# A change to a kernel

A Trainium2 kernel in raw Bass. Each change is traced through the code before it is run; then its result is given, and at the end why.

## The inputs

From the reference program:

~~~python
D_MODEL = 1024
BATCH = 1
SEQ = 256
DEPTH = 2
CHUNK = 64
SB_BLOCK = 128
EPS = 1e-6
GLA_HEADS = 4
GLA_HEAD_K = 64
GLA_HEAD_V = 128
GLA_DK = GLA_HEADS * GLA_HEAD_K
GLA_DV = GLA_HEADS * GLA_HEAD_V
GLA_GATE_RANK = 16
GLA_GATE_NORMALIZER = 16.0
SB_HEADS = 8
SB_HEAD_DIM = 64
SB_D = SB_HEADS * SB_HEAD_DIM
MIX_WIDTH = GLA_DV + SB_D
IN_WIDTH = 2 * GLA_DK + 2 * GLA_DV + GLA_GATE_RANK + 3 * SB_D
CONV_WIDTH = 31
D_FF = -(-8 * D_MODEL // (3 * 256)) * 256
N_EVEN = (DEPTH + 1) // 2
N_ODD = DEPTH // 2
DEPTH_2 = 1
GRID_W = 64
CTX_LEN = 256
MLA_HEADS = 4
MLA_Q_LORA = 256
MLA_KV_LORA = 128
MLA_NOPE = 128
MLA_ROPE = 64
MLA_V = 128
MLA_WIDTH = MLA_HEADS * MLA_V
ROPE_BASE = 10000.0
ATTN_BLOCK = 128
HG_HEADS = 4
HG_K = 128
HG_V = 64
HG_WIDTH = HG_HEADS * HG_V
HG_CHUNK = 64
FN_GROUPS = 4
FN_GROUP_DIM = 64
FN_WIDTH = FN_GROUPS * FN_GROUP_DIM
MIX_WIDTH_2 = MLA_WIDTH + HG_WIDTH + FN_WIDTH
FFN_HIDDEN = -(-8 * D_MODEL // (3 * 256)) * 256
O_CQ = 0
def setup_inputs(seed=0):
    out = dict(first_inputs(seed))
    for name, value in second_inputs(seed + 1).items():
        if name != "x":
            out[name + "_2"] = value
    return out
def setup_inputs(seed=0):
    import zlib
    import numpy as np
    out = dict(_drawn_inputs(seed))
    spreads = {}
    factors = {'hy_sb_q_norm': 4.834,
     'hy_sb_k_norm': 5.265,
     'cv_b_pw1': 5.537,
     'cv_b_dw': 2.832,
     'cv_ln_b': 5.964,
     'cv_b_pw2': 3.645,
     'ctx_2': 3.852,
     'b_mod_2': 2.721,
     'norm1_g_2': 8.0,
     'norm2_g_2': 16.706,
     'q_norm_g_2': 8.0,
     'kv_norm_g_2': 8.0,
     'hg_norm_g_2': 8.0}
    for name, (base, spread) in spreads.items():
        noise = np.random.default_rng([zlib.crc32(name.encode()), seed]).standard_normal(out[name].shape)
        drawn = base * np.exp(spread * noise) if base else spread * noise
        out[name] = __import__('jax').numpy.asarray(drawn.astype(out[name].dtype))
    for name, factor in factors.items():
        out[name] = (out[name] * factor).astype(out[name].dtype)
    return out
~~~

## The kernel

This version passes the check below. Parts that the changes do not touch are left out, as marked.

~~~python
from contextlib import ExitStack
import numpy as np
P = 128
D, T, KT = 1024, 256, 8
FT = 22
BLK = 16
UNIT = BLK * P
SLOTS, RAW_SLOTS = 3, 2
CHUNK = 64
TAPS = 31
ON_DVE = 1
TAPS_BY = (0, 3, 6, 11, 16, 21, 26, 31)
EPS = 1e-6
N_IN1, N_OUT, N_PW1, N_IN2 = 12, 4, 8, 11
N_FFN = 33
# ... lines 16 to 19 left out
U_FFN = [U_OUT1 + N_OUT, 0, 0]
# ... lines 21 to 25 left out
U_FFN[2] = U_OUT2 + N_OUT
UNITS = U_FFN[2] + N_FFN
PAR = {}
# ... lines 29 to 35 stand in the diff
N_PAR = _at
N_PAR0 = 8 + 8 * 16
CST = {"ones": (0, 128), "blk": (128, 128), "ident": (256, 128), "diag": (384, 32)}
# ... lines 39 to 49 left out
def program(nc, A):
# ... lines 51 to 54 left out
    with ExitStack() as ctx:
        sems = {}
        def S(name):
            if name not in sems:
                sems[name] = ctx.enter_context(nc.semaphore(name))
            return sems[name]
        base = -(-nc.sbuf_base // 64) * 64
        def at(name, kib, cols, dt=F32, parts=P):
            return nc.alloc_sbuf_tensor_at(name, [parts, cols], dt, offset=base + int(kib * 1024))
        raw = at("raw", 0, RAW_SLOTS * UNIT)[:, :].rearrange("p (s n) -> p s n", s=RAW_SLOTS)
        w_hi = at("w_hi", 16, SLOTS * UNIT, F32R)[:, :].rearrange("p (s n) -> p s n", s=SLOTS)
        w_lo = at("w_lo", 40, SLOTS * UNIT, F32R)[:, :].rearrange("p (s n) -> p s n", s=SLOTS)
        X = at("X", 64, KT * T)[:, :].rearrange("p (k t) -> p k t", k=KT)
        a_hi = at("a_hi", 72, KT * 2 * T, F32R)[:, :].rearrange("p (k s t) -> p k s t", k=KT, s=2)
        a_lo = at("a_lo", 88, KT * 2 * T, F32R)[:, :].rearrange("p (k s t) -> p k s t", k=KT, s=2)
        SQ = at("SQ", 104, KT * T)[:, :].rearrange("p (k t) -> p k t", k=KT)
        HN = at("HN", 112, KT * T)[:, :].rearrange("p (k t) -> p k t", k=KT)
        h_hi = at("h_hi", 120, 4 * T, F32R)[:, :].rearrange("p (j f t) -> p j f t", j=2, f=2)
        h_lo = at("h_lo", 124, 4 * T, F32R)[:, :].rearrange("p (j f t) -> p j f t", j=2, f=2)
        RSK = at("RSK", 136.875, 2)[:, :]
        SG = at("SG", 128, 2 * T)[:, :].rearrange("p (f t) -> p f t", f=2)
        HF = at("HF", 130, 2 * T)[:, :].rearrange("p (f t) -> p f t", f=2)
        RS = at("RS", 132, T)[:, :]
# ... lines 78 to 80 left out
        zero = at("zero", 138.625, 512, BF16)[:, :]
# ... lines 82 to 86 left out
        MOD = at("MOD", 206.5625, 96)[:, :].rearrange("p (n c) -> p n c", c=2)
        GSC = at("GSC", 206.9375, 24)[:, :].rearrange("p (n k) -> p n k", k=8)
        def prm(name, i=0, n=1):
            return par[:, PAR[name][0] + i:PAR[name][0] + i + n]
        ones, blk, ident = (cst[:, CST[n][0]:CST[n][0] + 128] for n in ("ones", "blk", "ident"))
        def c2(name):
            return cst2[:, CS2[name][0]:CS2[name][0] + CS2[name][1]]
        PS = ctx.enter_context(nc.psum_tensor("PS", [P, 8, 512], F32))[:, :, :]
# ... lines 95 to 150 left out
        MXS = at("MXS", 136.75, 32)[:, :]
# ... lines 152 to 183 left out
        o_hi = at("o_hi", 193.5, KT * T, F32R)[:, :].rearrange("p (k t) -> p k t", k=KT)
        o_lo = [at(f"o_lo{r}", kib, 4 * T, F32R)[:, :].rearrange("p (k t) -> p k t", k=4)
                for r, kib in enumerate((201.5, 182))]
# ... lines 187 to 192 stand in the diff
            return ap.rearrange("p s h t -> p (s h t)")
        OA = MIX[:, 0:4, :].rearrange("p k t -> p (k t)")
        def raw_ap(u):
            return A["wstream"][bass.ds(u, 1)].rearrange("a p n -> (a p) n")
        def split_hi(act, u, slot, rslot, n):
            act.wait_ge(S(f"raw_loaded{rslot}"), n * 16)
            if not (isinstance(u, int) and u < SLOTS):
                act.wait_ge(S("unit_done"), u - (SLOTS - 1))
            nc.scalar.activation(w_hi[:, slot, :], raw[:, rslot, :], ACT.Copy).then_inc(S("hi_done"), 1)
        def split_lo(dve, u, slot, rslot):
            dve.wait_ge(S("hi_done"), u + 1)
            dve.tensor_tensor(w_lo[:, slot, :], raw[:, rslot, :], w_hi[:, slot, :].bitcast(F32),
                              ALU.subtract).then_inc(S("lo_done"), 1)
# ... lines 206 to 215 left out
        def idle_products(bank, n):
            for _ in range(n):
                nc.tensor.matmul(PS[:, bank, :], zero[:, 0:P], zero, start=True, stop=True)
        def wblk(slot, b):
            return w_hi[:, slot, b * P:(b + 1) * P], w_lo[:, slot, b * P:(b + 1) * P]
        def feature_unit(slot, outs, src, wait_k=None, middle=None, mixed=False):
            for nb in range(2):
                if nb == 1 and middle is not None:
                    middle()
                for k in range(KT):
                    if nb == 0 and wait_k is not None:
                        wait_k(k)
                    H, L = wblk(slot, nb * KT + k)
                    xh, xl = (o_hi[:, k, :], o_lo[k // 4][:, k % 4, :]) if mixed else (a_hi[:, k, src, :], a_lo[:, k, src, :])
                    last = split_mm(outs[nb], H, L, xh, xl, k == 0, k == KT - 1)
            return last
        def feature_unit_by_input(slot, outs, src, wait_hi, wait_lo, one_bank=False):
# ... lines 233 to 244 left out
        def token_unit(slot, outs, wait_k=None, middle=None):
# ... lines 246 to 269 left out
        NORM_HN = {4: 0, 5: 1, 6: 2}
        RES = {1: 0, 2: 1, 3: 2, 4: 3, 5: 4, 6: 5}
        LN_EXP, SILU, SIGMOID = "natural_log_exp_and_others", "silu_and_others", "sigmoid_and_others"
        def table(name):
            nc.scalar.preload_act_table_set(name)
# ... lines 275 to 285 left out
        def norm_act(act, n, shift=None, split=True, before=None, after=None, meanwhile=None, units=None,
                     gain=None):
            if before:
                table(before)
            for j in range(4):
                if units is not None and j < 3:
                    hi(act, units + j + 3)
                wait_x(act, n, j)
                nc.scalar.activation(SQ[:, 2 * j:2 * j + 2, :], X[:, 2 * j:2 * j + 2, :], ACT.Square)\
                    .then_inc(S("norm_sq"), 1)
                if gain:
                    for k in (2 * j, 2 * j + 1):
                        i = nc.scalar.activation(HN[:, k, :], X[:, k, :], ACT.Copy, scale=gain(k))
                    i.then_inc(S("norm_hi"), 1)
            if meanwhile:
                meanwhile()
            norm_factor(act, n, after)
            if not split:
                return
            for j in range(4):
                if shift is None:
                    act.wait_ge(S("norm_hn"), 8 * NORM_HN[n] + 2 * j + 2)
                    nc.scalar.activation(a_hi[:, 2 * j:2 * j + 2, 0, :], HN[:, 2 * j:2 * j + 2, :], ACT.Copy)\
                        .then_inc(S("norm_hi"), 1)
                else:
                    for k in (2 * j, 2 * j + 1):
                        act.wait_ge(S("norm_hn"), 8 * NORM_HN[n] + k + 1)
                        nc.scalar.activation(a_hi[:, k, 0, :], HN[:, k, :], ACT.Identity, bias=shift(k))\
                            .then_inc(S("norm_hi"), 1)
# ... lines 315 to 346 left out
        def folded_act(act, n, before=None, after=None, units=None, last=None):
# ... lines 348 to 380 left out
        def norm_pe(pe, n):
# ... lines 382 to 385 left out
            for k in tiles:
                if k in (4, 6):
                    pe.wait_ge(S("norm_sq"), 4 * n + k // 2 + 1)
                i = nc.tensor.matmul(PS[:, 6, 0:T], ones, SQ[:, k, :], start=k == 0, stop=k == tiles[-1],
                                     skip_group_check=True)
# ... lines 391 to 397 left out
        def norm_dve(dve, n, gain, shift):
            dve.wait_ge(S("norm_rs"), n + 1)
            def low(k):
                dve.wait_ge(S("norm_hi"), NORM_HI[n] + k + 1)
                dve.scalar_tensor_tensor(a_lo[:, k, 0, :], HN[:, k, :], shift(k), a_hi[:, k, 0, :].bitcast(F32),
                                         ALU.add, ALU.subtract).then_inc(S("act_lo"), 1)
            for k in range(KT):
                dve.scalar_tensor_tensor(HN[:, k, :], X[:, k, :], gain(k), RS, ALU.mult, ALU.mult)\
                    .then_inc(S("norm_hn"), 1)
                if k > 1:
# ... lines 408 to 420 stand in the diff
        def wait_act(pe, event, k):
            pe.wait_ge(S("act_lo"), ACT_LO[event] + k // 2 + 1)
        def wait_hi_tile(pe, n, k):
            pe.wait_ge(S("norm_hi"), NORM_HI[n] + k + 1)
# ... lines 425 to 432 left out
        def mix_split_act(act, m, ready, quarters=range(4)):
            for j in quarters:
                ks = slice(2 * j, 2 * j + 2)
                ready(act, j)
                nc.scalar.activation(mix_operands(m, ks)[0], MIX[:, ks, :], ACT.Copy).then_inc(S("mix_hi"), 1)
        def mix_split_lo(eng, m, quarters=range(4)):
            for j in quarters:
                ks = slice(2 * j, 2 * j + 2)
# ... lines 441 to 443 left out
        def out_units_pe(pe, u0, event, update, src=0, sums=None):
# ... lines 445 to 458 left out
        PAIRS = FT // 2
        def ffn_pe(pe, f, event, norm=None, sums=None):
# ... lines 461 to 463 left out
            def gate_up(u, slot, part, bank, j, first=False, middle=None):
# ... lines 465 to 467 left out
                for t in range(2):
# ... lines 469 to 472 left out
                    for e in range(4):
# ... lines 474 to 480 left out
                        i = nc.tensor.matmul(out, a_lo[:, k, src, ts], wh, start=False, stop=k == KT - 1,
                                             skip_group_check=True)
# ... lines 483 to 485 left out
            def gate_up_by_input(u, slot, part, bank):
                pe.wait_ge(S("lo_done"), u + 1)
                for e in range(4):
                    k = 4 * part + e
                    wh, wl = (w[:, slot, e * 512:(e + 1) * 512] for w in (w_hi, w_lo))
# ... lines 491 to 496 left out
                    for t in range(2):
                        out, ts = PS[:, bank + t, :], slice(t * P, (t + 1) * P)
                        i = nc.tensor.matmul(out, a_lo[:, k, 0, ts], wh, start=False, stop=k == KT - 1,
                                             skip_group_check=True)
# ... lines 501 to 510 left out
            def down(u, slot, j, par_, parts=(0, 1)):
                if 0 in parts:
                    pe.wait_ge(S("lo_done"), u + 1)
                    pe.wait_ge(S("h_lo_done"), j + (f * PAIRS + 1))
                for kk in parts:
                    for nb in range(KT):
                        H, L = wblk(slot, kk * KT + nb)
                        i = split_mm(PS[:, nb // 2, (nb % 2) * T:(nb % 2 + 1) * T], H, L, h_hi[:, par_, kk, :],
# ... lines 519 to 524 stand in the diff
                for nb in range(KT):
                    for kk in range(2):
                        H, L = wblk(slot, kk * KT + nb)
                        i = split_mm(PS[:, nb // 2, (nb % 2) * T:(nb % 2 + 1) * T], H, L, h_hi[:, par_, kk, :],
                                     h_lo[:, par_, kk, :], False, False, skip_group_check=True)
                    if nb % 2:
                        i.then_inc(S("down_done" if nb < 7 else "unit_done"), 1)
                if sums:
                    norm_pe(pe, sums)
            def turn(i, o, last=False, first=False):
                for r in range(2):
                    u, slot = u0 + 2 + 6 * o + 3 * r, (u0 + 2 + 3 * r) % SLOTS
                    j, par_ = i * 2 + (1 + r + 2 * o), (1 + r) % 2
                    bank = 4 + 2 * par_
# ... lines 539 to 550 stand in the diff
                    norm_tokens_pe(pe, norm)
                gate_up(u0 + 1, (u0 + 1) % SLOTS, 1, 4, None, True, None if f else lambda: norm_tokens_pe(pe, norm))
            else:
                gate_up_by_input(u0, u0 % SLOTS, 0, 4)
                gate_up_by_input(u0 + 1, (u0 + 1) % SLOTS, 1, 4)
            if norm:
# ... lines 557 to 569 stand in the diff
            def gates(u, bank, j):
                for t in range(2):
                    if t == 0:
                        act.wait_ge(S("gu_half"), j + (f * PAIRS + 1))
                    else:
                        act.wait_ge(S("unit_done"), u + 1)
                    nc.scalar.activation(SG[:, t, :], PS[:, bank + t, 0:T], ACT.Silu,
                                         scale=RSK[:, t:t + 1] if folded else 1.0).then_inc(S("silu_done"), 1)
            def hidden_hi(bank, j, par_):
                act.wait_ge(S("h_tr"), j + (f * PAIRS + 1))
                nc.scalar.activation(h_hi[:, par_].rearrange("p f t -> p (f t)"), PS[:, bank, :], ACT.Copy)\
                    .then_inc(S("h_hi_done"), 1)
# ... lines 582 to 597 stand in the diff
                act.wait_ge(S("norm_rs"), 2)
                gates(u0 + 1, 4, 0)
                hi(act, u0 + 3)
                act.wait_ge(S("crow_loaded"), 16)
# ... lines 602 to 607 stand in the diff
                gates(u0 + 1, 4, 0)
            turn(0, 0, between)
            if between:
                turn(0, 1, between)
                with act.Fori(0, turns - 3) as i:
                    turn(i, 2)
# ... lines 614 to 620 stand in the diff
        def mod_at(op):
            return (op // 2, op % 2) if op < 32 else (op - 16, 0)
        def mod_rows(dve, op):
# ... lines 624 to 629 left out
            dve.tensor_tensor_reduce(out=MODJ, in0=modraw[:, n % 2, :], in1=CROW[:, c, :], scale=1.0, scalar=0.0,
                                     op0=ALU.mult, op1=ALU.add, accum_out=MOD[:, n, c:c + 1]).then_inc(S("mod_done"), 1)
        def ffn_dve(dve, f, gate=None, folded=False, behind=None, between=None, mods=None, sums=None):
            u0 = U_FFN[f]
            turns = (PAIRS - 1) // 2
# ... lines 635 to 643 left out
            def hidden_lo(bank, j, par_):
                dve.wait_ge(S("h_hi_done"), j + (f * PAIRS + 1))
                dve.tensor_tensor(h_lo[:, par_].rearrange("p f t -> p (f t)"), PS[:, bank, :],
                                  h_hi[:, par_].rearrange("p f t -> p (f t)").bitcast(F32), ALU.subtract)\
                    .then_inc(S("h_lo_done"), 1)
            def ahead(i, w):
                if not (isinstance(i, int) and i * 6 + w >= UNITS):
                    split_lo(dve, i * 6 + w, w % SLOTS, w % RAW_SLOTS)
# ... lines 652 to 668 stand in the diff
                    ahead(i, v + 4)
                    row(n + 2)
            lo(dve, u0 + 2)
            if f == 0:
                products(4, 0)
                lo(dve, u0 + 3)
            else:
                lo(dve, u0 + 3)
# ... lines 677 to 682 stand in the diff
                    turn(0, o, between)
# ... lines 684 to 691 stand in the diff
                    ks = slice(2 * j, 2 * j + 2)
                    dve.tensor_tensor(X[:, ks, :], X[:, ks, :], PS[:, j, :].rearrange("p (k t) -> p k t", k=2),
                                      ALU.add).then_inc(S("x_updated"), 1)
                    if behind is not None and j:
                        folded_lo(dve, behind, j - 1)
                else:
# ... lines 698 to 701 left out
                    i.then_inc(S("x_updated"), 1)
# ... lines 703 to 710 left out
        prm_eps = epsc[:, 0:1]
        QK_BANK = (6, 6, 4, 5)
        def IN1_BANK(u):
            return u - 2 if u in (2, 3) else 4 + u % 2
# ... lines 715 to 720 stand in the diff
            for j in range(2):
                sp.dma_start(X[:, 4 * j:4 * j + 4, :].rearrange("p k t -> p (k t)"),
                             A["xT"][:, 4 * j * T:(4 * j + 4) * T]).then_inc(S(f"x_loaded{j}"), 16)
            for e, name in enumerate(("raw_first", "raw_loaded0")):
                cols = slice(e * UNIT // 2, (e + 1) * UNIT // 2)
                sp.dma_start(raw[:, 0, cols], raw_ap(0)[:, cols]).then_inc(S(name), 16)
            sp.dma_start(raw[:, 1, :], raw_ap(1)).then_inc(S("raw_loaded1"), 16)
            def packed(k):
                sp.wait_ge(S("cu_done"), k + 1)
                if k >= ON_DVE + 4:
                    sp.wait_ge(S("conv_done"), k - 3 - ON_DVE)
                for g in range(4):
                    one = CU[32 * g:32 * g + 32, k, 0:PACKT]
                    shifted = bass.AP(one.tensor, one.offset, [one.ap[0], [1, 4], [1, PACKT]])
                    sp.dma_start(U4[k % 4][:, g, :], shifted).then_inc(S(f"u4_loaded{k % 4}"), 16)
            for u in range(RAW_SLOTS, UNITS):
                if U_PW1 + 4 + ON_DVE <= u < U_PW1 + 4 + KT:
# ... lines 738 to 747 stand in the diff
            pe.wait_ge(S("memset_done"), 1)
            idle_products(2, 10)
# ... lines 750 to 758 left out
            def factor_columns():
                pe.wait_ge(S("norm_rs"), 1)
# ... lines 761 to 764 left out
            def in1_by_input(u, middle=None):
                outs = [PS[:, 4 + u, t * T:(t + 1) * T] for t in range(2)]
                for k in range(KT):
# ... lines 768 to 777 left out
                    wh, wl = (w[:, u, k * 256:(k + 1) * 256] for w in (w_hi, w_lo))
                    for t, out in enumerate(outs):
# ... lines 780 to 782 left out
                        last = nc.tensor.matmul(out, xh, wl, start=False, stop=k == KT - 1, skip_group_check=True)
# ... lines 784 to 888 left out
            def out1(j, ks, blocks=range(2)):
# ... lines 890 to 893 left out
                for nb in blocks:
                    for k in ks:
                        wait_act(pe, "o1", k)
                        H, L = wblk(u % SLOTS, nb * KT + k)
# ... lines 898 to 1063 left out
            def ml_scores(i):
# ... lines 1065 to 1069 left out
                if i >= 2:
                    pe.wait_ge(S("ml_exp"), i - 1)
                nc.tensor.matmul(PS[:, b, :], QN[:, h, t * P:(t + 1) * P], KN[:, h, :], start=True, stop=False)
# ... lines 1073 to 1079 stand in the diff
                    pe.wait_ge(S("ml_pt"), i - 1)
                for c in range(4):
                    j = nc.tensor.transpose(PS[:, 4 + i % 2, c * P:(c + 1) * P], PR[:, i % 2, c * P:(c + 1) * P], ident)
# ... lines 1083 to 1226 left out
            out2_low_inputs(1, late).then_inc(S("unit_done"), 1)
            for j in range(1, N_OUT):
                if j == 1:
                    pe.wait_ge(S("out2_half"), 2)
                else:
                    pe.wait_ge(S("lo_done"), U_OUT2 + j + 1)
                if j >= 2:
                    pe.wait_ge(S("x_updated"), 4 * 4 + j - 1)
                feature_unit((U_OUT2 + j) % SLOTS, [PS[:, 4 + j % 2, nb * T:(nb + 1) * T] for nb in range(2)], 0,
# ... lines 1236 to 1243 stand in the diff
            act.dma_start(par[:, N_PAR0:], A["par"][:, N_PAR0:]).then_inc(S("par_rest"), 16)
            table(LN_EXP)
# ... lines 1246 to 1248 left out
            def first_tiles(j):
# ... lines 1250 to 1252 left out
                i.then_inc(S("norm_hi"), 1)
            def half_hi(u, e):
                cols = slice(e * UNIT // 2, (e + 1) * UNIT // 2)
# ... lines 1256 to 1261 left out
            for e in range(2):
                cols = slice(e * UNIT // 4, (e + 1) * UNIT // 4)
# ... lines 1264 to 1609 left out
            nc.scalar.activation(RSO, PS[:, 0, :], ACT.Ln, scale=1.0 / 64, bias=prm_eps).then_inc(S("hg_r"), 1)
            act.wait_ge(S("hg_r"), 1)
            nc.scalar.activation(RSO, RSO, ACT.Exp, scale=-0.5).then_inc(S("hg_r"), 1)
            for k in (4, 5):
                act.wait_ge(S("hg_out"), k - 3)
                i = nc.scalar.activation(o_hi[:, k, :], MIX[:, k, :], ACT.Copy)
            i.then_inc(S("mix_hi"), 1)
# ... lines 1617 to 1623 stand in the diff
            dve.memset(epsc, EPS).then_inc(S("memset_done"), 1)
            dve.memset(RESET, 1.0).then_inc(S("memset_done"), 1)
            dve.wait_ge(S("memset_done"), 3)
# ... lines 1627 to 1632 left out
            def half_lo(u, e):
                cols = slice(e * UNIT // 2, (e + 1) * UNIT // 2)
                dve.wait_ge(*((S("hi_done"), u + 1) if e else (S("first_hi"), 3)))
# ... lines 1636 to 1639 left out
            for e in range(2):
                cols = slice(e * UNIT // 4, (e + 1) * UNIT // 4)
# ... lines 1642 to 1789 left out
            def scaled(k):
                dve.wait_ge(S("unit_done"), U_PW1 + k + 1)
                if k == 0:
                    dve.wait_ge(S("norm_rs"), 3)
                if k >= 2:
                    dve.wait_ge(S("cu_done"), k - 1)
                dve.tensor_tensor(PWR[:, k % 2, :].rearrange("p (a t) -> p a t", a=2),
                                  PS[:, 4 + k % 2, :].rearrange("p (a t) -> p a t", a=2),
                                  RS.unsqueeze(1).to_broadcast([P, 2, T]), ALU.mult).then_inc(S("pw_done"), 1)
# ... lines 1799 to 1869 left out
            dve.tensor_tensor(MOD[:, 0:16, :], MOD[:, 0:16, :], prm("bmod", 0, 16).unsqueeze(2).to_broadcast([P, 16, 2]),
                              ALU.add).then_inc(S("modv"), 1)
            dve.wait_ge(S("modv"), 1)
            for n, c in enumerate((0, 1)):
                dve.scalar_tensor_tensor(GSC[:, n, :], MOD[:, 8:16, c], 1.0, prm("n1g", 0, 8), ALU.add, ALU.mult)\
# ... lines 1875 to 1885 left out
            dve.tensor_tensor(MOD[:, 16:48, 0], MOD[:, 16:48, 0], prm("bmod", 16, 32), ALU.add).then_inc(S("modv"), 1)
            dve.wait_ge(S("modv"), 4)
            dve.scalar_tensor_tensor(GSC[:, 2, :], MOD[:, 32:40, 0], 1.0, prm("n2g", 0, 8), ALU.add, ALU.mult)\
# ... lines 1889 to 1953 left out
            dve.scalar_tensor_tensor(CKN, CKV[:, 0, :], prm("kvg"), RS2[:, 512:1024], ALU.mult, ALU.mult)\
# ... lines 1955 to 1957 left out
                i = dve.scalar_tensor_tensor(CQN[:, k, :], XO[:, k, :], prm("qng", k), RS2[:, 0:T], ALU.mult, ALU.mult)
# ... lines 1959 to 1979 left out
                i = dve.tensor_scalar(XO[:, 6 + a, :], XO[:, 6 + a, :], prm("hgg", a), None, ALU.mult)
# ... lines 1981 to 2004 left out
                    .then_inc(S("hg_copied"), 1)
            ml_max(0)
# ... lines 2007 to 2014 stand in the diff
                    ml_max(i + 1)
                if i == 0:
# ... lines 2017 to 2061 left out
            def out2_low_half(j, e):
                u, cols = U_OUT2 + j, slice(1024 * e, 1024 * e + 1024)
# ... lines 2064 to 2088 left out
            def gated(j):
                for e in range(2):
                    k = 2 * j + e
                    i = dve.scalar_tensor_tensor(X[:, k, :], PS[:, 4 + j % 2, e * T:(e + 1) * T], MOD[:, 16 + k, 0:1],
                                                 X[:, k, :], ALU.mult, ALU.add)
# ... lines 2094 to 2101 stand in the diff
            pool.wait_ge(S("act_lo"), 8)
            pool.dma_start(CROW.rearrange("p c f -> p (c f)"), A["crow"]).then_inc(S("crow_loaded"), 16)
            for m in range(2):
                pool.dma_start(modraw[:, m, :], A["wmod"][m]).then_inc(S(f"mod_loaded{m}"), 16)
            pool.dma_start(CTX.rearrange("p k t -> p (k t)"), A["ctxT"]).then_inc(S("ctx_loaded"), 16)
            def mod_tiles(first, last):
                for n in range(first, last):
                    pool.wait_ge(S("mod_done"), 2 * (n - 1) if n <= 17 else n + 15)
                    pool.dma_start(modraw[:, n % 2, :], A["wmod"][n]).then_inc(S(f"mod_loaded{n % 2}"), 16)
# ... lines 2111 to 2131 left out
            for r, keys in enumerate((KPE, KPO)):
                if r:
                    pool.wait_ge(S("hg_zero"), 2)
                pool.memset(keys[half(1 - r), :], 0.0).then_inc(S("hg_zero"), 1)
                pool.wait_ge(S("hg_zero"), 2 * r + 1)
                pool.tensor_copy(keys[half(r), T:2 * T], CKV[half(r), 1, T:2 * T]).then_inc(S("hg_zero"), 1)
            pool.wait_ge(S("hg_zero"), 4)
            pool.wait_ge(S("ml_v"), 4)
            for buf in (QM0, KM0, SC):
                pool.memset(buf, 0.0).then_inc(S("hg_zero"), 1)
            for l in range(6):
# ... lines 2143 to 2148 stand in the diff
def _feature_units(blocks):
    b = np.stack(blocks)
# ... lines 2151 to 2161 stand in the diff
    return np.stack(out + [dn[-1]])
def _cols(a):
    return a.reshape(-1, P).T
# ... lines 2165 to 2169 left out
def _constants():
# ... lines 2171 to 2174 left out
    after = (i[:, None] > i[None, :]).astype(np.float32)
    before = (i[:, None] < i[None, :]).astype(np.float32)
# ... lines 2177 to 2184 left out
    masks.append(np.eye(64, dtype=bool))
# ... lines 2186 to 2206 left out
def _lay_out(v):
# ... lines 2208 to 2212 left out
    units = [_token_units(gv), fm(gk, gq, gr), _token_units(sv), fm(sk, sq), fm(f["hy_w_out"][0]),
             _ffn_units(f["ffn_w_gate"][0], f["ffn_w_up"][0], f["ffn_w_down"][0])]
    pw = _tiles(f["cv_w_pw1"][0])
    units += [_feature_units([t for j in range(8) for t in (pw[j], pw[8 + j])]), fm(f["cv_w_pw2"][0]),
              _ffn_units(f["ffn_w_gate"][1], f["ffn_w_up"][1], f["ffn_w_down"][1])]
    w2 = f["w_in_2"][0]
    c = np.cumsum([0, 256, 128, 64, 512, 512, 512, 256, 256, 256])
    cq, ckv, kr, hq, hff, hfb, hi, hg, fn = (w2[:, a:b] for a, b in zip(c[:-1], c[1:]))
# ... lines 2221 to 2227 stand in the diff
    uq = f["w_uq_2"][0].reshape(256, 4, 192)
    uq = np.concatenate([uq[:, :, :128].reshape(256, 512), uq[:, :, 128:].reshape(256, 256)], 1)
    uq = uq.reshape(2, P, 768).transpose(1, 0, 2).reshape(P, 1536)
    ukv = f["w_ukv_2"][0].reshape(P, 4, 256)
    ukv = np.concatenate([ukv[:, :, :128].reshape(P, 512), ukv[:, :, 128:].reshape(P, 512)], 1)
    g2 = np.zeros((P, 256), np.float32)
    g2[:16] = f["hy_w_gate2"][0]
    cc = np.stack([_cols(f["c_2"][0]), _cols(f["c_ctx_2"])], 2).reshape(P, 16)
    par = np.concatenate([
        _cols(f["mix_norm"][0]), glr.reshape(KT, P, 16).transpose(1, 0, 2).reshape(P, -1), _cols(f["mix_norm"][1]), _cols(f["ffn_norm"][0]), _cols(f["ffn_norm"][1]),
        _cols(f["hy_gla_norm"][0]), _cols(np.tile(f["hy_sb_q_norm"][0], 2)), _cols(np.tile(f["hy_sb_k_norm"][0], 2)),
        _cols(f["hy_b_gate"][0]), _cols(f["cv_b_pw1"][0]), _cols(f["cv_b_dw"][0]), _cols(f["cv_ln_g"][0]),
# ... lines 2240 to 2252 stand in the diff
def kernel(**inputs):
    import concourse.bacc as bacc
    from concourse import mybir
# ... lines 2256 to 2258 left out
    A = {k: nc.dram_tensor(k, a.shape, mybir.dt.float32, kind="ExternalInput").ap() for k, a in arrays.items()}
    A["out"] = nc.dram_tensor("out", (P, KT * T), mybir.dt.float32, kind="ExternalOutput").ap()
# ... lines 2261 to 2264 stand in the diff
~~~

## The check

Each version is built for the chip and then run in the instruction-level simulator with its race detector on. The run must end, and the outputs must be finite and agree with the reference within bounds. A version can fail by a data race, a semaphore race, a deadlock, NaN or inf, wrong values, a read of memory that it has not written, or a refusal by the build. The simulator fills memory that was never written with NaN and refuses most reads of bytes that still belong to an earlier tile. The race detector takes semaphore waits and drains, with what follows from them, as order. Queue order serves between TensorE's matmuls and transposes, except in the row-tile case below; on another engine it does not order a compute instruction's write after an earlier compute instruction's read, whatever the distance. It also counts as data races, when nothing orders them, two engines on one PSUM bank and 32-partition quadrant, reads included; two matmuls from different row tiles of one tiling mode into one bank and quadrant; and two Pool instructions in which different Q7 cores both read or both write the same 16 partitions, the cores being counted from each operand's start partition. A wait on an engine's compute instruction covers its earlier compute instructions. Most reads of SBUF or PSUM bytes last written under another tensor's name are refused, padding included.

## Change 1, to the kernel above

~~~diff
--- before.py
+++ after.py
@@ -29,7 +29,7 @@
 _at = 0
 for _name, _n in (("mixn0", 8), ("wglr", 8 * 16), ("mixn1", 8), ("ffnn0", 8), ("ffnn1", 8), ("glan", 1), ("sbq", 1), ("sbk", 1),
                   ("bgate", 2), ("bpw1", 16), ("bdw", 8), ("lng", 8), ("lnb", 8), ("bpw2", 8), ("wdw", 256),
-                  ("c2", 16), ("bmod", 48), ("n1g", 8), ("n2g", 8), ("qng", 2), ("kvg", 1), ("hgg", 2), ("fing", 8),
+                  ("c2", 16), ("bmod", 48), ("n1g", 8), ("n2g", 8), ("qng", 2), ("kvg", 1), ("hgg", 2),
                   ("wgate2", 256)):
     PAR[_name] = (_at, _n)
     _at += _n
@@ -187,6 +187,12 @@
         SQO = at("SQO", 140, 512)[:, :]
         OH = at("OH", 142, 512)[:, :]
         RSO = at("RSO", 146, 512)[:, :]
+        G2R = at("G2R", 164, D)[:, :]
+        FNR = at("FNR", 168, D)[:, :]
+        YT = at("YT", 104, 2 * D)[:, :]
+        OUTT = at("OUTT", 112, 2 * D)[:, :].rearrange("p (t d) -> p t d", t=2)
+        XF = at("XF", 172, 512)[:, :]
+        SS = at("SS", 174, 16)[:, :]
         def by_chunk(ap, c):
             return ap.rearrange("p (m c v) -> p m c v", c=2, v=CHUNK)[:, :, c, :]
         def fl(ap):
@@ -408,13 +414,6 @@
                     low(k - 2)
             low(KT - 2)
             low(KT - 1)
-        def final_dve(dve):
-            dve.wait_ge(S("norm_rs"), 7)
-            for j in range(4):
-                ks = slice(2 * j, 2 * j + 2)
-                dve.wait_ge(S("norm_hi"), NORM_HI[6] + j + 1)
-                dve.tensor_tensor(HN[:, ks, :], HN[:, ks, :], RS.unsqueeze(1).to_broadcast([P, 2, T]), ALU.mult)\
-                    .then_inc(S("norm_hn"), 2)
         ACT_LO = {"mix0": 0, "o1": 4, "ffn0": 8, "mix1": 12, "cv": 16, "ffn1": 20, "ctx": 24, "mix2": 28, "o2": 36,
                   "ffn2": 40}
         NORM_HI = {4: 16, 5: 24, 6: 32}
@@ -519,6 +518,31 @@
                                      h_lo[:, par_, kk, :], False, False, skip_group_check=True)
                 if 1 in parts:
                     i.then_inc(S("unit_done"), 1)
+            def down_tokens(u, slot, j, par_, parts=(0, 1)):
+                if 0 in parts:
+                    pe.wait_ge(S("lo_done"), u + 1)
+                    pe.wait_ge(S("h_lo_done"), j + (f * PAIRS + 1))
+                for kk in parts:
+                    for t in range(2):
+                        for e in range(2):
+                            i = token_products(slot, par_, kk, t, slice(512 * e, 512 * e + 512))
+                if 1 in parts:
+                    i.then_inc(S("unit_done"), 1)
+            def token_products(slot, par_, kk, t, cols):
+                out = PS[:, 2 * t + cols.start // 512, cols.start % 512:cols.start % 512 + cols.stop - cols.start]
+                hh, hl = (h[:, par_, kk, t * P:(t + 1) * P] for h in (h_hi, h_lo))
+                wh, wl = (w[:, slot, kk * D + cols.start:kk * D + cols.stop] for w in (w_hi, w_lo))
+                nc.tensor.matmul(out, hh, wh, start=False, stop=False, skip_group_check=True)
+                nc.tensor.matmul(out, hl, wh, start=False, stop=False, skip_group_check=True)
+                return nc.tensor.matmul(out, hh, wl, start=False, stop=False, skip_group_check=True)
+            def down_tokens_last(u, slot, j, par_):
+                pe.wait_ge(S("lo_done"), u + 1)
+                pe.wait_ge(S("h_lo_done"), j + (f * PAIRS + 1))
+                for t in range(2):
+                    for e in range(2):
+                        for kk in range(2):
+                            i = token_products(slot, par_, kk, t, slice(512 * e, 512 * e + 512))
+                        i.then_inc(S("tail_mm"), 1)
             def down_last(u, slot, j, par_):
                 pe.wait_ge(S("lo_done"), u + 1)
                 pe.wait_ge(S("h_lo_done"), j + (f * PAIRS + 1))
@@ -539,12 +563,13 @@
                     gate_up(i * 6 + u, slot, 0, bank, None if first and r == 0 else j - 1)
                     hidden_transpose(bank ^ 2, j - 1)
                     gate_up(i * 6 + (u + 1), (slot + 1) % SLOTS, 1, bank, j)
+                    down_products = down_tokens if f == 2 else down
                     if last and r == 1:
-                        down(i * 6 + (u + 2), (slot + 2) % SLOTS, j - 1, 1 - par_, (0,))
+                        down_products(i * 6 + (u + 2), (slot + 2) % SLOTS, j - 1, 1 - par_, (0,))
                         hidden_transpose(bank, j)
-                        down(i * 6 + (u + 2), (slot + 2) % SLOTS, j - 1, 1 - par_, (1,))
+                        down_products(i * 6 + (u + 2), (slot + 2) % SLOTS, j - 1, 1 - par_, (1,))
                     else:
-                        down(i * 6 + (u + 2), (slot + 2) % SLOTS, j - 1, 1 - par_)
+                        down_products(i * 6 + (u + 2), (slot + 2) % SLOTS, j - 1, 1 - par_)
             if norm:
                 gate_up(u0, u0 % SLOTS, 0, 4, None, True)
                 if f:
@@ -557,13 +582,18 @@
                 pe.wait_ge(S("norm_rs"), norm + 1)
             if f:
                 pe.wait_ge(S("x_updated"), 4 * (2 * f - 1) + 4)
-            for b in range(4):
-                nc.tensor.matmul(PS[:, b, :], zero[:, 0:P], zero, start=True, stop=True)
+            if f == 2:
+                pe.wait_ge(S("tail_act"), G2_READ)
+            else:
+                for b in range(4):
+                    nc.tensor.matmul(PS[:, b, :], zero[:, 0:P], zero, start=True, stop=True)
             turn(0, 0, first=True)
             with pe.Fori(0, turns - 2) as i:
                 turn(i, 1)
             turn(0, turns - 1, last=True)
-            down_last(u0 + N_FFN - 1, (u0 + N_FFN - 1) % SLOTS, PAIRS - 1, (PAIRS - 1) % 2)
+            (down_tokens_last if f == 2 else down_last)(u0 + N_FFN - 1, (u0 + N_FFN - 1) % SLOTS, PAIRS - 1,
+                                                        (PAIRS - 1) % 2)
+        G2_READ = 2
         def ffn_act(act, f, folded=False, between=None):
             u0 = U_FFN[f]
             turns = (PAIRS - 1) // 2
@@ -582,16 +612,26 @@
             def ahead(i, w):
                 if not (isinstance(i, int) and i * 6 + w >= UNITS):
                     split_hi(act, i * 6 + w, w % SLOTS, w % RAW_SLOTS, i * 3 + (w // RAW_SLOTS + 1))
-            def turn(i, o, meanwhile=None):
+            def scaled_hi(i, w, j):
+                act.wait_ge(S("raw_scaled"), j + 1)
+                act.wait_ge(S("unit_done"), i * 6 + w - (SLOTS - 1))
+                nc.scalar.activation(w_hi[:, w % SLOTS, :], raw[:, w % RAW_SLOTS, :], ACT.Copy).then_inc(S("hi_done"), 1)
+            def turn(i, o, meanwhile=None, last=False):
                 for r in range(2):
                     v = u0 + 2 + 6 * o + 3 * r
                     j, par_ = i * 2 + (1 + r + 2 * o), (1 + r) % 2
                     bank = 4 + 2 * par_
-                    ahead(i, v + 2)
+                    if f == 2:
+                        scaled_hi(i, v + 2, j - 1)
+                    else:
+                        ahead(i, v + 2)
                     hidden_hi(bank ^ 2, j - 1, 1 - par_)
                     if meanwhile:
                         meanwhile(2 * o + r)
-                    ahead(i, v + 3)
+                    if f == 2 and last and r == 1:
+                        scaled_hi(i, v + 3, j)
+                    else:
+                        ahead(i, v + 3)
                     gates(i * 6 + (v + 1), bank, j)
                     ahead(i, v + 4)
             if f == 0:
@@ -602,6 +642,11 @@
                 nc.scalar.activation(CROW, CROW, ACT.Silu).then_inc(S("crow_done"), 1)
             else:
                 hi(act, u0 + 2)
+                if f == 2:
+                    act.wait_ge(S("tail_mm"), 1)
+                    for e in range(2):
+                        nc.scalar.activation(G2R[:, 512 * e:512 * e + 512], PS[:, 6 + e, :], ACT.Copy)\
+                            .then_inc(S("tail_act"), 1)
                 hi(act, u0 + 3)
                 if folded:
                     act.wait_ge(S("norm_rs"), 2 * f + 2)
@@ -614,7 +659,7 @@
             else:
                 with act.Fori(0, turns - 2) as i:
                     turn(i, 1)
-            turn(0, turns - 1)
+            turn(0, turns - 1, last=True)
             hidden_hi(4 + 2 * ((PAIRS - 1) % 2), PAIRS - 1, (PAIRS - 1) % 2)
             hi(act, u0 + N_FFN + 1)
         MOD_OPS = 64
@@ -652,17 +697,25 @@
             def row(n):
                 if mods is not None and mods + n < MOD_OPS:
                     mod_rows(dve, mods + n)
-            def turn(i, o, meanwhile=None):
+            def scaled(i, w):
+                dve.wait_ge(S(f"raw_loaded{w % RAW_SLOTS}"), (i * 3 + (w // RAW_SLOTS + 1)) * 16)
+                both = raw[:, w % RAW_SLOTS, :].rearrange("p (f d) -> p f d", f=2)
+                dve.tensor_tensor(both, both, G2R.unsqueeze(1).to_broadcast([P, 2, D]), ALU.mult).then_inc(S("raw_scaled"), 1)
+            def turn(i, o, meanwhile=None, last=False):
                 for r in range(2):
                     v = u0 + 2 + 6 * o + 3 * r
                     j, par_ = i * 2 + (1 + r + 2 * o), (1 + r) % 2
                     bank = 4 + 2 * par_
                     n = 2 + 6 * o + 3 * r
+                    if f == 2:
+                        scaled(i, v + 2)
                     ahead(i, v + 2)
                     hidden_lo(bank ^ 2, j - 1, 1 - par_)
                     row(n)
                     if meanwhile and 2 * o + r < 5:
                         meanwhile(2 * o + r)
+                    if f == 2 and last and r == 1:
+                        scaled(i, v + 3)
                     ahead(i, v + 3)
                     products(bank, j)
                     row(n + 1)
@@ -677,6 +730,8 @@
                 products(4, 0)
             row(0)
             row(1)
+            if f == 2:
+                dve.wait_ge(S("tail_act"), G2_READ)
             turn(0, 0, between)
             if mods is not None:
                 for o in range(1, turns - 1):
@@ -684,8 +739,10 @@
             else:
                 with dve.Fori(0, turns - 2) as i:
                     turn(i, 1)
-            turn(0, turns - 1)
+            turn(0, turns - 1, last=True)
             hidden_lo(4 + 2 * ((PAIRS - 1) % 2), PAIRS - 1, (PAIRS - 1) % 2)
+            if f == 2:
+                return
             for j in range(4):
                 dve.wait_ge(*((S("down_done"), 3 * f + j + 1) if j < 3 else (S("unit_done"), u0 + N_FFN)))
                 if gate is None:
@@ -715,6 +772,7 @@
         def half(e):
             return slice(64 * e, 64 * e + 64)
         GLA_MM = {"ranks": 1, "factors": 2, "gate": 3, "keys": 4, "updates": 5, "outputs": 6, "sums": 7}
+        GLA_MM = {"ranks": 1, "factors": 2, "gate": 3, "keys": 4, "updates": 5, "outputs": 6, "sums": 7}
         block = ctx.enter_context(nc.Block())
         @block.sync
         def _(sp):
@@ -738,10 +796,10 @@
                     packed(u - U_PW1 - 4)
                 sp.wait_ge(S("lo_done"), u - RAW_SLOTS + 1)
                 sp.dma_start(raw[:, u % RAW_SLOTS, :], raw_ap(u)).then_inc(S(f"raw_loaded{u % RAW_SLOTS}"), 16)
-            for j in range(4):
-                sp.wait_ge(S("norm_hn"), 8 * NORM_HN[6] + 2 * j + 2)
-                sp.dma_start(A["out"][:, 2 * j * T:(2 * j + 2) * T],
-                             HN[:, 2 * j:2 * j + 2, :].rearrange("p k t -> p (k t)")).then_inc(S("out_stored"), 16)
+            for b, done in ((0, 1), (1, 2), (3, 4)):
+                sp.wait_ge(S("out_done"), done)
+                sp.dma_start(A["out"][:, 512 * b:512 * b + 512], OUTT[:, b // 2, 512 * (b % 2):512 * (b % 2) + 512])\
+                    .then_inc(S("out_stored"), 16)
             sp.wait_ge(S("out_stored"), 64)
         @block.tensor
         def _(pe):
@@ -1073,7 +1131,7 @@
                 nc.tensor.matmul(PS[:, b, :], QR[:, (h // 2) * T + t * P:(h // 2) * T + (t + 1) * P], (KPE, KPO)[h % 2],
                                  start=False, stop=True).then_inc(S("ml_s"), 1)
             def ml_transpose(i):
-                pe.wait_ge(S("ml_p"), i + 1)
+                pe.wait_ge(S("ml_p"), 2 * i + 2)
                 if i == 0:
                     pe.wait_ge(S("ml_v_read"), 4)
                 if i >= 2:
@@ -1236,8 +1294,16 @@
                              middle=(lambda: pe.wait_ge(S("lo_done"), U_OUT2 + 2)) if j == 1 else None, mixed=True)\
                     .then_inc(S("unit_done"), 1)
             norm_pe(pe, 5)
-            idle_products(7, 8)
-            ffn_pe(pe, 2, "ffn2", sums=6)
+            for t in range(2):
+                for k in range(KT):
+                    nc.tensor.matmul(PS[:, 2 * t + k // 4, (k % 4) * P:(k % 4 + 1) * P], X[:, k, t * P:(t + 1) * P], ident,
+                                     start=k % 4 == 0, stop=False, is_transpose=True, skip_group_check=True)
+            pe.wait_ge(S("norm_ln"), 6)
+            for k in range(KT):
+                i = nc.tensor.matmul(PS[:, 6 + k // 4, (k % 4) * P:(k % 4 + 1) * P],
+                                     MOD[:, 40 + k, 0:1].to_broadcast([P, P]), ident, start=True, stop=True)
+            i.then_inc(S("tail_mm"), 1)
+            ffn_pe(pe, 2, "ffn2")
         @block.scalar
         def _(act):
             act.dma_start(par[:, 0:N_PAR0], A["par"][:, 0:N_PAR0]).then_inc(S("par_loaded"), 16)
@@ -1617,7 +1683,31 @@
             hi(act, U_OUT2 + 2)
             norm_act(act, 5, lambda k: MOD[:, 24 + k, 0:1], after=SILU, units=U_OUT2)
             ffn_act(act, 2)
-            norm_act(act, 6, split=False, before=LN_EXP, gain=lambda k: prm("fing", k))
+            table(LN_EXP)
+            def tail_squares(b, done):
+                act.wait_ge(S("tail_mm"), 2 + b)
+                nc.scalar.activation(YT[:, 512 * b:512 * b + 512], PS[:, b, :], ACT.Square, accum_out=SS[:, b:b + 1])\
+                    .then_inc(S("tail_act"), 1)
+                act.wait_ge(S("tail_act"), G2_READ + done + 1)
+            def tail_carry(t):
+                nc.scalar.activation(SS[:, 8 + t:9 + t], SS[:, 2 * t:2 * t + 1], ACT.Identity, scale=1.0 / D, bias=prm_eps)\
+                    .then_inc(S("tail_act"), 1)
+            def tail_factor(t, done):
+                nc.scalar.activation(SS[:, 12 + t:13 + t], SS[:, 2 * t + 1:2 * t + 2], ACT.Ln, scale=1.0 / D,
+                                     bias=SS[:, 8 + t:9 + t]).then_inc(S("tail_act"), 1)
+                act.wait_ge(S("tail_act"), G2_READ + done + 1)
+                nc.scalar.activation(SS[:, 14 + t:15 + t], SS[:, 12 + t:13 + t], ACT.Exp, scale=-0.5)\
+                    .then_inc(S("tail_act"), 1)
+            for t in range(2):
+                tail_squares(2 * t, 5 * t)
+                tail_carry(t)
+                tail_squares(2 * t + 1, 5 * t + 2)
+                tail_factor(t, 5 * t + 3)
+            act.wait_ge(S("tail_act"), G2_READ + 10)
+            act.wait_ge(S("out_done"), 3)
+            nc.scalar.activation(OUTT[:, 1, 0:512], XF, ACT.Copy, scale=SS[:, 15:16]).then_inc(S("tail_act"), 1)
+            act.wait_ge(S("tail_act"), G2_READ + 11)
+            act.dma_start(A["out"][:, D:D + 512], OUTT[:, 1, 0:512]).then_inc(S("out_stored"), 16)
         @block.vector
         def _(dve):
             dve.memset(zero, 0.0).then_inc(S("memset_done"), 1)
@@ -2007,8 +2097,8 @@
             ml_max(1)
             for i in range(8):
                 dve.wait_ge(S("ml_exp"), i + 1)
-                dve.reciprocal(MXS[:, 16 + i:17 + i], MXS[:, 8 + i:9 + i]).then_inc(S("ml_rc"), 1)
-                dve.wait_ge(S("ml_rc"), i + 1)
+                dve.reciprocal(MXS[:, 16 + i:17 + i], MXS[:, 8 + i:9 + i]).then_inc(S("ml_p"), 1)
+                dve.wait_ge(S("ml_p"), 2 * i + 1)
                 dve.tensor_scalar(PR[:, i % 2, :], PR[:, i % 2, :], MXS[:, 16 + i:17 + i], None, ALU.mult)\
                     .then_inc(S("ml_p"), 1)
                 if 1 <= i < 7:
@@ -2094,8 +2184,17 @@
                 i.then_inc(S("x_updated"), 1)
             residual_units(U_OUT2, gated, sums=5)
             norm_dve(dve, 5, lambda k: GSC[:, 2, k:k + 1], lambda k: MOD[:, 24 + k, 0:1])
-            ffn_dve(dve, 2, lambda k: MOD[:, 40 + k, 0:1], sums=6)
-            final_dve(dve)
+            ffn_dve(dve, 2)
+            dve.wait_ge(S("frow_loaded"), 16)
+            for b in (0, 1, 3):
+                t, cols = b // 2, slice(512 * (b % 2), 512 * (b % 2) + 512)
+                if b == 3:
+                    dve.wait_ge(S("tail_act"), G2_READ + 6)
+                    dve.tensor_tensor(XF, PS[:, 2, :], FNR[:, 0:512], ALU.mult).then_inc(S("out_done"), 1)
+                if b % 2 == t:
+                    dve.wait_ge(S("tail_act"), G2_READ + 5 * t + 5)
+                dve.scalar_tensor_tensor(OUTT[:, t, cols], PS[:, b, :], SS[:, 14 + t:15 + t], FNR[:, cols],
+                                         ALU.mult, ALU.mult).then_inc(S("out_done"), 1)
         @block.gpsimd
         def _(pool):
             mix_split_lo(pool, 0, (0, 1))
@@ -2143,6 +2242,8 @@
                 pair_exponents(0, l)
             for l in range(6):
                 pair_exponents(1, l)
+            pool.wait_ge(S("x_updated"), 17)
+            pool.dma_start(FNR, A["frow"]).then_inc(S("frow_loaded"), 16)
 def _tiles(a):
     k, n = a.shape
     return a.reshape(k // P, P, n // P, P).transpose(2, 0, 1, 3)
@@ -2151,11 +2252,13 @@
     return b.reshape(-1, BLK, P, P).transpose(0, 2, 1, 3).reshape(-1, P, UNIT)
 def _token_units(w):
     return w.reshape(KT, P, -1, 256).transpose(2, 1, 0, 3).reshape(-1, P, UNIT)
-def _ffn_units(wg, wu, wd):
+def _ffn_units(wg, wu, wd, by_token=False):
     d = wd.reshape(FT, P, KT, P).transpose(0, 2, 1, 3)
     gu = np.stack([wg.reshape(KT, P, FT // 2, 256), wu.reshape(KT, P, FT // 2, 256)], 3)
     gu = gu.transpose(2, 0, 1, 3, 4).reshape(FT // 2, 2, 4, P, 512).transpose(0, 1, 3, 2, 4).reshape(FT, P, UNIT)
     dn = [np.concatenate([d[2 * j], d[2 * j + 1]]).transpose(1, 0, 2).reshape(P, UNIT) for j in range(FT // 2)]
+    if by_token:
+        dn = list(wd.reshape(FT // 2, 2, P, D).transpose(0, 2, 1, 3).reshape(FT // 2, P, UNIT))
     out = [gu[0], gu[1]]
     for j in range(1, FT // 2):
         out += [gu[2 * j], gu[2 * j + 1], dn[j - 1]]
@@ -2221,7 +2324,7 @@
     units += [fm(np.concatenate([ckv, kr, kr], 1), hff, hfb), _token_units(hi), fm(cq, hq, hg, fn),
               fm(f["w_out_2"][0])]
     gu = f["w_gate_up_2"][0]
-    units += [_ffn_units(gu[:, :FT * P], gu[:, FT * P:], f["w_down_2"][0])]
+    units += [_ffn_units(gu[:, :FT * P], gu[:, FT * P:], f["w_down_2"][0], True)]
     wstream = np.concatenate(units)
     cst, csb, cs2 = _constants()
     wf = f["w_fourier_2"][0].reshape(2, P, 256).transpose(1, 0, 2).reshape(P, 512)
@@ -2240,13 +2343,13 @@
         _cols(f["cv_ln_b"][0]), _cols(f["cv_b_pw2"][0]),
         _packed_taps(f["cv_w_dw"][0]), cc, _cols(f["b_mod_2"][0]),
         _cols(f["norm1_g_2"][0]), _cols(f["norm2_g_2"][0]), _cols(f["q_norm_g_2"][0]), _cols(f["kv_norm_g_2"][0]),
-        _cols(f["hg_norm_g_2"][0]), _cols(f["final_norm_g_2"]),
-        g2], 1)
+        _cols(f["hg_norm_g_2"][0]), g2], 1)
     act = lambda a: a[0].T.reshape(KT, P, T).transpose(1, 0, 2).reshape(P, KT * T)
     arrays = {
         "wstream": wstream, "wmod": f["w_mod_2"][0].T.reshape(MODB, P, 1024),
         "crow": np.broadcast_to(np.concatenate([f["c_2"][0], f["c_ctx_2"]]), (P, 2048)),
         "xT": act(f["x"]), "ctxT": act(f["ctx_2"]), "par": par, "cst": cst, "csb": csb,
+        "frow": np.broadcast_to(f["final_norm_g_2"], (P, D)),
         "cst2": np.concatenate([cs2, wf], 1), "mlw": np.concatenate([uq, ukv], 1),
     }
     return {k: np.ascontiguousarray(a, dtype=np.float32) for k, a in arrays.items()}
@@ -2261,4 +2364,4 @@
     program(nc, A)
     r = run_bass_kernel_spmd(nc, [arrays], core_ids=[0])
     y = r.results[0]["out"]
-    return np.ascontiguousarray(y.reshape(P, KT, T).transpose(1, 0, 2).reshape(D, T).T.reshape(1, T, D))
+    return np.ascontiguousarray(y.reshape(P, 2, D).transpose(1, 0, 2).reshape(1, T, D))
~~~

### Trace

1. The diff, in order.
- PAR drops "fing" (8 columns), so "wgate2" moves down.
- New SBUF names: G2R 164 to 168 KiB, FNR 168 to 172, XF 172 to 174, SS from 174, YT over SQ (104 to 112), OUTT over HN (112 to 120).
- final_dve is removed.
- ffn_pe: down_tokens, token_products and down_tokens_last (tail_mm). For f == 2 the zero matmuls give way to a wait on tail_act.
- ffn_act: scaled_hi (raw_scaled), and a copy of banks 6 and 7 into G2R (tail_act).
- ffn_dve: scaled() multiplies raw in place, and f == 2 returns early. A duplicate GLA_MM line is inert.
- SP: three stores on out_done.
- ml_p now also counts the reciprocals.
- PE: X transposes into banks 0 to 3, gate broadcasts into banks 6 and 7.
- ACT and DVE tails, Pool load of frow, host layouts.

2. PAR and host. Both the name list and the concatenation lose one 8-column item between hgg and wgate2, so offsets agree. The only printed reader of "fing" is removed. frow is [128, 1024], like FNR.

3. ml_p. DVE trip i: `dve.reciprocal(...)` raises it to 2i+1, the wait asks 2i+1, and tensor_scalar raises it to 2i+2. PE asks `2 * i + 2`. For i = 0, 3, 7 these are 2, 8, 16. One engine increments in order, so no alternative increment meets a wait. Another waiter on ml_p in the omitted ACT lines cannot be excluded; none is printed.

4. X transposes. Is X final? norm_pe(5) waits norm_sq up to 24, whose squares follow ACT's wait on X. Thus DVE's last gated write precedes them, as do earlier DVE and ACT accesses to banks 0 to 3. Output for t, k is bank 2t+k//4, columns (k%4)*128: t=0,k=0 gives bank 0 column 0; t=0,k=5 bank 1 column 128; t=1,k=7 bank 3 column 384. In each bank k%4 == 0 carries start, and the other three find clear bits and overwrite.

5. Would the transposes leave the bits set, so that `start=False` down products add? The Trainium skill's PSUM page says an fp32 transpose did set its bits, while bf16 output did not; the never-accumulating rule is for 1- and 2-byte elements. X and ident are fp32, so the products add onto X. No zero matmul in f == 2 wipes them. This closes.

6. Gate broadcast. Stationary MOD[:, 40+k, 0:1] broadcast to 128 by 128 with a moving identity gives out[m, n] = MOD[n, 40+k], at bank 6+k//4. Each start clears bits only, and data in the other columns stays. Bank 6 held norm 5's sum; `pe.wait_ge(S("norm_ln"), 6)` is meant to cover ACT's Ln. Its increment line is left out; seven norms in order suit a count of 6. MOD's writes precede DVE's later x_updated increments.

7. G2R. ACT waits tail_mm 1, then makes two copies, bringing tail_act to 2. PE next writes banks 4 and 5 for u0 and u0+1, then waits tail_act 2 before turn 0 uses bank 6. DVE waits 2 before scaling. Deadlock? ACT's hi(u0+2) needs unit_done u0, already met; hi(u0+3) needs gate_up u0, which PE issues before its wait. It closes.

8. Down units. Offsets are 0,1 then (2,3,4), (5,6,7) and so on, with dn10 at 32. v+2 is offset 4 for j=1, 16 for j=5, 31 for j=10. ACT asks raw_scaled j: 1, 5, 10. The last r==1 trip scales v+3, offset 32, with count 11 on both sides, and v+4 equals UNITS and is skipped. In Fori, `(i * 3 + (w // RAW_SLOTS + 1)) * 16` is the loading count that ahead uses; i*6 keeps parity and slot.

9. In-place raw. DVE waits for the load, then writes. ACT reads after raw_scaled. split_lo waits hi_done, which follows that write by semaphore, and SP refills only after lo_done. DVE has completed lo of v+1 before scaled(v+2), so the SP load of v+2 is allowed. On the last trip ACT runs hidden_hi before scaled_hi(v+3), and DVE runs hidden_lo before scaled(v+3): no cycle.

10. Product layout. The by_token unit is [p, kk, 1024], read as kk*D+cols. h_hi[:, par_, kk, 128 tokens] is stationary, giving tokens by 512, exactly one bank. The last unit raises tail_mm after banks 0, 1, 2, 3 to 2, 3, 4, 5.

11. ACT tail. Beyond G2_READ, t=0 gives square 1, carry 2, square 3, Ln 4, Exp 5; t=1 gives 6 to 10. Waits are 1, 3, 4, then 6, 8, 9, so the Ln's SS operands are complete. At bank b ACT waits tail_mm 2+b, so PE has left that bank. The factor is exp(-0.5 ln(sum/D+eps)), matching RMS normalisation.

12. DVE tail. b=0 waits 5, when ACT has finished banks 0 and 1. DVE on 0 and 1 may overlap ACT on 2 and 3. XF reads bank 2 after count 6, while ACT moves to bank 3. b=3 waits count 10, after ACT's read of bank 3. Could XF collide with ACT on bank 2? Count 6 is that read's own increment, and ACT later takes XF from SBUF. No shared bank remains.

13. Stores. out_done: b0 1, b1 2, XF 3, b3 4; SP asks 1, 2, 4. ACT asks 3, scales XF, waits count 11, stores columns 1024 to 1535. Four stores give 64, and only the full total is waited for. The host reshape to (P, 2, D) fits.

14. Overlaid buffers. YT follows norm_pe(5)'s reads of SQ through tail_mm. OUTT follows the HN reads, which precede operands PE consumed. FNR loads after x_updated 17, which follows a complete output unit and hence all mixed operands. Names previously at 164 to 174 KiB are in omitted lines; FNR is the earliest writer there. It is fully written before DVE's frow_loaded wait passes.

15. Weighing. No printed line gives a fault. The riskiest new access is the down accumulation onto the transposed X, closed by the fp32 transpose setting its bits. Next is the in-place scaling of raw, closed by raw_scaled and hi_done. Residual risk lies in the omitted norm_ln count, other ml_p waiters and old tenants of 164 to 174 KiB. The forecast is a pass.

Verdict before the run: it passes the check (chance of passing: 77 in 100).

### Result

The version passed the check. It also gave the right result on a Trainium2 chip.

## Why change 1 passed

A near version failed with a data race:

~~~text
PsumBankConflict: PSUM bank conflict (core 0): Activation READ(PS) and the earlier DVE READ(PS) both use PSUM bank 2, partitions 0-31, and nothing orders them: the earlier instruction is DVE instruction #758 and engine Activation is only synchronized with DVE instructions through #757.
Prior Instruction I-8771 : DVE TensorTensor wait:S[tail_mm]>=4 out=[dt.float32@XF_159_set:[[512, 128], [1, 512]]] in=[dt.float32@PS_set+1024:[[4096, 128], [1, 512]], dt.float32@FNR_156_set:[[1024, 128], [1, 512]]] op=AluOpType.mult  update:S[out_done]++1
[cut]
~~~

From that version to this one:

~~~diff
--- before.py
+++ after.py
@@ -797,6 +797,6 @@
                 sp.wait_ge(S("lo_done"), u - RAW_SLOTS + 1)
                 sp.dma_start(raw[:, u % RAW_SLOTS, :], raw_ap(u)).then_inc(S(f"raw_loaded{u % RAW_SLOTS}"), 16)
-            for n, b in enumerate((0, 1, 3)):
-                sp.wait_ge(S("out_done"), n + 2)
+            for b, done in ((0, 1), (1, 2), (3, 4)):
+                sp.wait_ge(S("out_done"), done)
                 sp.dma_start(A["out"][:, 512 * b:512 * b + 512], OUTT[:, b // 2, 512 * (b % 2):512 * (b % 2) + 512])\
                     .then_inc(S("out_stored"), 16)
@@ -1297,6 +1297,6 @@
             for t in range(2):
                 for k in range(KT):
-                    i = nc.tensor.transpose(PS[:, 2 * t + k // 4, (k % 4) * P:(k % 4 + 1) * P], X[:, k, t * P:(t + 1) * P],
-                                            ident)
+                    nc.tensor.matmul(PS[:, 2 * t + k // 4, (k % 4) * P:(k % 4 + 1) * P], X[:, k, t * P:(t + 1) * P], ident,
+                                     start=k % 4 == 0, stop=False, is_transpose=True, skip_group_check=True)
             pe.wait_ge(S("norm_ln"), 6)
             for k in range(KT):
@@ -1705,5 +1705,5 @@
                 tail_factor(t, 5 * t + 3)
             act.wait_ge(S("tail_act"), G2_READ + 10)
-            act.wait_ge(S("out_done"), 1)
+            act.wait_ge(S("out_done"), 3)
             nc.scalar.activation(OUTT[:, 1, 0:512], XF, ACT.Copy, scale=SS[:, 15:16]).then_inc(S("tail_act"), 1)
             act.wait_ge(S("tail_act"), G2_READ + 11)
@@ -2187,8 +2187,9 @@
             ffn_dve(dve, 2)
             dve.wait_ge(S("frow_loaded"), 16)
-            dve.wait_ge(S("tail_mm"), 4)
-            dve.tensor_tensor(XF, PS[:, 2, :], FNR[:, 0:512], ALU.mult).then_inc(S("out_done"), 1)
             for b in (0, 1, 3):
                 t, cols = b // 2, slice(512 * (b % 2), 512 * (b % 2) + 512)
+                if b == 3:
+                    dve.wait_ge(S("tail_act"), G2_READ + 6)
+                    dve.tensor_tensor(XF, PS[:, 2, :], FNR[:, 0:512], ALU.mult).then_inc(S("out_done"), 1)
                 if b % 2 == t:
                     dve.wait_ge(S("tail_act"), G2_READ + 5 * t + 5)
~~~

The easiest break is PSUM bank 2, which two engines read in the tail. ACT squares it in `tail_squares(2 * t, 5 * t)`, released by `act.wait_ge(S("tail_mm"), 2 + b)`, that is 4. DVE multiplies it into XF.

In the near version DVE also waited only on tail_mm at 4, so both reads were released by the same PE increment with no order between them. The message names exactly that DVE TensorTensor and an Activation READ(PS) of bank 2. The Activation instruction's own line is cut, but the bank 2 square is the only ACT read of that bank in the printed tail.

Here DVE waits `G2_READ + 6` = 8. The sixth ACT increment after G2_READ belongs to the bank 2 square, so that read has finished. ACT then moves to bank 3, and DVE takes bank 3 only at `G2_READ + 10`. Banks 0 and 1 are covered by `G2_READ + 5`. Moving XF to third place makes `out_done` run 1, 2, 3, 4, which ACT's wait of 3 and SP's waits of 1, 2, 4 match.

The rule, from the PSUM page and the check: two engines may not touch one bank and quadrant unordered, two reads included. On chip such colliding reads raise an error and mostly return wrong data; no chip run of the near version is shown.

The trace in hindsight. The forecast was right. Step 12 decided it: count 6 is the increment of ACT's own bank 2 read, and DVE's bank 3 access waits for count 10. Step 11's counts 1 to 10, step 13's `out_done` values and step 8's raw_scaled counts 1, 5, 10, 11 recount correctly. No step's conclusion is found false, but step 6's "seven norms" is the number before the change: norm 6 is removed, six remain, and the count of 6 still fits norm 5. Steps 3, 4, 6 and 14 lean partly on left-out lines: other `ml_p` waiters, `wait_x`, the `norm_ln` increment and the earlier tenants of 164 to 174 KiB. The pass settles these for the simulator, and the correct chip result agrees. It also bears out step 5, that products with `start=False` add onto the fp32 transposes of X.

To carry over. When a tail is split so that ACT and DVE both read the same PSUM banks, check for each bank that one reader waits on the other's completion count. A shared wait on the TensorE producer orders neither reader against the other.
